# A change to a kernel

A Trainium2 kernel in raw Bass. Each change is traced through the code before it is run; then its result is given, and at the end why.

## The inputs

From the reference program:

~~~python
D_MODEL = 1024
BATCH = 1
SEQ = 512
DEPTH = 2
N_A = DEPTH // 2
N_B = DEPTH - N_A
D_FF = 2816
NORM_EPS = 1e-6
RW_HEAD_DIM = 64
RW_HEADS = D_MODEL // RW_HEAD_DIM
LORA_DECAY = 64
LORA_ICLR = 64
LORA_GATE = 160
RW_GN_EPS = 64e-5
NSA_HEADS = 16
NSA_GROUPS = 4
HEADS_PER_GROUP = NSA_HEADS // NSA_GROUPS
HEAD_DIM = D_MODEL // NSA_HEADS
L_CMP = 32
D_CMP = 16
L_SEL = 64
N_SEL = 16
WINDOW = 512
CMP_HIDDEN = 256
Q_BLK = 32
ROPE_THETA = 10000.0
FORCE_SCORE = 1e6
NEG_INF = -1e30
kernel_name = 'rwkv7_nsa_yoco_macaron'
~~~

The reference program's inputs, by name, type and shape:

~~~text
x: float32 [1, 512, 1024]
norm_ffn1: float32 [2, 1024]
ffn1_w_gate: float32 [2, 1024, 2816]
ffn1_w_up: float32 [2, 1024, 2816]
ffn1_w_down: float32 [2, 2816, 1024]
norm_mix: float32 [2, 1024]
norm_ffn2: float32 [2, 1024]
ffn2_w_gate: float32 [2, 1024, 2816]
ffn2_w_up: float32 [2, 1024, 2816]
ffn2_w_down: float32 [2, 2816, 1024]
rw_mu: float32 [1, 6, 1024]
rw_w_rkv: float32 [1, 3, 1024, 1024]
rw_w0: float32 [1, 1024]
rw_w_lora_a: float32 [1, 1024, 64]
rw_w_lora_b: float32 [1, 64, 1024]
rw_a0: float32 [1, 1024]
rw_a_lora_a: float32 [1, 1024, 64]
rw_a_lora_b: float32 [1, 64, 1024]
rw_g_lora_a: float32 [1, 1024, 160]
rw_g_lora_b: float32 [1, 160, 1024]
rw_k_k: float32 [1, 1024]
rw_k_a: float32 [1, 1024]
rw_r_k: float32 [1, 16, 64]
rw_gn_w: float32 [1, 1024]
rw_gn_b: float32 [1, 1024]
rw_w_o: float32 [1, 1024, 1024]
kv_norm: float32 [1024]
kv_w: float32 [1024, 1536]
kv_k_norm: float32 [3, 64]
cmp_pos_k: float32 [32, 64]
cmp_k_w1: float32 [2048, 256]
cmp_k_w2: float32 [256, 64]
cmp_pos_v: float32 [32, 64]
cmp_v_w1: float32 [2048, 256]
cmp_v_w2: float32 [256, 64]
nsa_w_q: float32 [1, 1024, 1072]
nsa_q_norm: float32 [1, 64]
nsa_w_o: float32 [1, 1024, 1024]
~~~

## The kernel

This version passes the check below. Parts that the changes do not touch are left out, as marked.

~~~python
from contextlib import ExitStack
import numpy as np
import concourse.bass as bass
from concourse import mybir
ALU = mybir.AluOpType
ACT = mybir.ActivationFunctionType
AX = mybir.AxisListType
F32 = mybir.dt.float32
F32R = mybir.dt.float32r
P = 128
T = 512
D = 1024
ND = D // P
# ... lines 14 to 19 left out
def fp(view):
    return view.bitcast(F32)
# ... lines 22 to 61 left out
        def _(sp):
            for sem in s.values():
                sp.sem_clear(sem)
# ... lines 65 to 78 left out
def load_unit(sp, s, core, slot, count, source, cols=None):
# ... lines 80 to 82 left out
def split_unit(dve, s, core, slot, rounds, count, k, m=P, cols=None):
# ... lines 84 to 92 left out
    nc.vector.tensor_tensor(lo, raw, fp(hi), ALU.subtract).then_inc(s["w_ready"], 1)
# ... lines 94 to 107 left out
def sum_squares(core, pool, s, sq="sq", sq_sum="sq_sum"):
    for d in range(ND):
# ... lines 110 to 112 left out
        before = core.sq_sum[:] if d else core.zero[:, 0:1].to_broadcast([P, T])
        core.nc.gpsimd.tensor_tensor(core.sq_sum[:], core.sq[:, d % 2], before, ALU.add).then_inc(s[sq_sum], 1)
    pool.wait_ge(s[sq_sum], ND)
class Norm:
# ... lines 117 to 123 left out
    def scalar(self, act):
        core, s = self.core, self.s
        A = core.nc.scalar.activation
        for d in range(ND):
            A(self.hi[:, d], core.x[:, d], ACT.Copy, scale=self.gain[:, d:d + 1]).then_inc(s["h_hi"], 1)
# ... lines 129 to 131 left out
        A(self.ms[:], self.p_ms[:], ACT.Sqrt, scale=1.0 / D, bias=core.eps[:, 0:1]).then_inc(s["ms"], 1)
    def vector_low(self, dve, tiles):
        for d in tiles:
            dve.wait_ge(self.s["h_hi"], d + 1)
            self.core.nc.vector.scalar_tensor_tensor(out=self.lo[:, d], in0=self.core.x[:, d], scalar=self.gain[:, d:d + 1],
                                                     in1=fp(self.hi[:, d]), op0=ALU.mult, op1=ALU.subtract).then_inc(self.s["h_lo"], 1)
# ... lines 138 to 152 left out
def ffn(core, tag, x_gain, w_gate, w_up, w_down, ahead):
# ... lines 154 to 158 left out
    with ExitStack() as ctx:
        s, sb, ps = open_stage(core, ctx, tag, FFN_SEMS)
        open_ring(core, sb)
        gated = sb("gated", [P, T])
# ... lines 163 to 170 left out
        block = ctx.enter_context(nc.Block())
        @block.sync
        def _(sp):
            unit = 0
            for f0, nf in groups:
                skip = 1 if f0 == 0 else 0
                with sp.Fori(0, nf // 2 - skip) as i:
                    for j in range(4):
                        w = gate if j % 2 == 0 else up
                        src = w[:, :, bass.ds(2 * P * i + (f0 + 2 * skip + j // 2) * P, P)]
                        load_unit(sp, s, core, j, 4 * i + (unit + 4 * skip + j), src)
                unit += 2 * nf
                with sp.Fori(0, ND // 4) as i:
                    for j in range(4):
                        src = down[:, f0:f0 + nf, bass.ds(4 * P * i + j * P, P)]
                        load_unit(sp, s, core, j, 4 * i + (unit + j), src)
                unit += ND
            sp.wait_ge(s["w_ready"], done(unit - 1))
            load_ahead(sp, core, ahead)
        @block.vector
        def _(dve):
# ... lines 192 to 201 left out
            for f0, nf in groups:
# ... lines 203 to 214 left out
                for d in range(ND):
# ... lines 216 to 218 left out
                    nc.vector.scalar_tensor_tensor(out=core.x[:, d], in0=p_down[:, d % 2], scalar=0.5, in1=core.x[:, d],
                                                   op0=ALU.mult, op1=ALU.add).then_inc(s["x_done"], 1)
# ... lines 221 to 270 left out
        def _(act):
            act.sem_inc(s["silu"], 1)
            norm.scalar(act)
            ftile = 0
            for f0, nf in groups:
                with act.Fori(0, nf // 2) as i:
                    for j in range(2):
                        f = 2 * i + (ftile + j)
                        act.wait_ge(s["gate"], f + 1)
                        act.wait_ge(s["act32"], f + 1)
                        nc.scalar.activation(gated[:], gsc[:, j], ACT.Silu).then_inc(s["silu"], 1)
                        act.wait_ge(s["act32"], f + 2)
                        act.sem_inc(s["ready"], 1)
                        nc.scalar.activation(flat(ahi[:, one(2 * i + j)]), act32[:], ACT.Copy).then_inc(s["a_hi"], 1)
                ftile += nf
            square_tiles(core, act, s, ("x_done", 2 + (len(groups) - 1) * ND + 1))
        @block.gpsimd
        def _(pool):
# ... lines 289 to 292 left out
            for f0, nf in groups:
                with pool.Fori(0, nf // 2) as i:
                    for j in range(2):
# ... lines 296 to 299 left out
                        nc.gpsimd.tensor_tensor(act32[:], gated[:], usc[:, j], ALU.mult).then_inc(s["act32"], 1)
                        pool.wait_ge(s["a_hi"], f + 1)
                        pool.sem_inc(s["ready"], 1)
                        nc.gpsimd.tensor_tensor(flat(alo[:, one(2 * i + j)]), act32[:], flat(fp(ahi[:, one(2 * i + j)])),
                                                ALU.subtract).then_inc(s["a_lo"], 1)
# ... lines 305 to 311 left out
def mix_project(core, tag, rkv, lora):
# ... lines 313 to 317 left out
    for name, _, units in PASSES:
# ... lines 319 to 327 left out
    with ExitStack() as ctx:
# ... lines 329 to 339 left out
        block = ctx.enter_context(nc.Block())
# ... lines 341 to 353 left out
        def _(sp):
            for name, _, n in PASSES:
                def load(unit, slot, rounds, e, j):
                    if isinstance(unit, int) and unit < SLOTS:
                        return
                    if name in MAIN:
                        src = wide[MAIN.index(name)][:, :, bass.ds(e * P, P)]
                    else:
                        m = widths[name][j]
                        src = narrow[name].rearrange("(k p) e -> p k e", p=P)[:, :, j * P:j * P + m]
                    load_unit(sp, s, core, slot, unit, src, cols(name, src.shape[2]))
                units_of(sp, name, load, unrolled=True)
            sp.wait_ge(s["w_ready"], done(sum(n for _, _, n in PASSES) - 1))
            load_ahead(sp, core, first_units(ins["rw_w_o"][0]))
        @block.vector
        def _(dve):
# ... lines 370 to 372 left out
            def mix_tile(name, m, slot, d):
# ... lines 374 to 377 left out
                nc.vector.tensor_tensor(dx[slot % 2][:], flat(hd[:, :, 0:T]), flat(hd[:, :, 1:T + 1]),
                                        ALU.subtract).then_inc(s["dx"], 1)
                dve.wait_ge(s["dx"], m + 1)
                dve.wait_ge(s["mix_lo"], m + 1)
                nc.vector.scalar_tensor_tensor(out=mix32[:, slot], in0=dx[slot % 2][:], scalar=mu,
                                               in1=flat(hd[:, :, 1:T + 1]), op0=ALU.mult, op1=ALU.add).then_inc(s["mix32"], 1)
# ... lines 384 to 394 left out
            for name, _, n in PASSES:
                def step(unit, slot, rounds, e, j):
                    m = P if name in MAIN else widths[name][j]
                    if not (isinstance(unit, int) and unit == 0):
                        split_unit(dve, s, core, slot, rounds, unit, ND, m, cols(name, m))
                    for b, other in enumerate(beside.get(name, [])):
                        made = len(beside[name])
                        mix_tile(other, e * made + (began[name] + b), (made * j + b) % 4, e)
                units_of(dve, name, step, unrolled=True)
        @block.scalar
        def _(act):
# ... lines 406 to 408 left out
            nc.scalar.activation(ms[:], p_ms[:], ACT.Sqrt, scale=1.0 / D, bias=core.eps[:, 0:1]).then_inc(s["ms"], 1)
            def round_tile(name, m, slot, d):
                act.wait_ge(s["mix32"], m + 1)
                dst = mhi[:, buf[name], d] if isinstance(d, int) else flat(mhi[:, buf[name], one(d)])
                nc.scalar.activation(dst, mix32[:, slot], ACT.Copy).then_inc(s["mix_hi"], 1)
            for d in range(ND):
                round_tile("r", d, d % 4, d)
            for name, _, n in PASSES:
                def step(unit, slot, rounds, e, j):
# ... lines 418 to 421 left out
                    if name in MAIN:
# ... lines 423 to 425 left out
                        nc.scalar.activation(staged[:, turn], p_out[:, slot], ACT.Copy).then_inc(s["out"], 1)
# ... lines 427 to 429 left out
                    else:
                        m = widths[name][j]
                        act.wait_ge(s["pad"], 1)
                        func = {"lw": ACT.Tanh, "la": ACT.Copy, "lg": ACT.Sigmoid}[name]
                        out = lora["lg"][0:m, j] if name == "lg" else lora["wa"][cols(name, m), 0]
                        nc.scalar.activation(out, p_out[cols(name, m), slot], func).then_inc(s["out"], 1)
                units_of(act, name, step)
# ... lines 437 to 439 left out
        def _(pool):
            pool.sem_inc(s["mix_lo"], 4)
            pool.sem_inc(s["st0"], 16)
            pool.sem_inc(s["st1"], 16)
            def low_tile(name, m, slot, d):
                pool.wait_ge(s["mix_hi"], m + 5)
                if isinstance(d, int):
                    dst, hi = mlo[:, buf[name], d], fp(mhi[:, buf[name], d])
                else:
                    dst, hi = flat(mlo[:, buf[name], one(d)]), flat(fp(mhi[:, buf[name], one(d)]))
                nc.gpsimd.tensor_tensor(dst, mix32[:, slot], hi, ALU.subtract).then_inc(s["mix_lo"], 1)
            for d in range(ND):
                low_tile("r", d, d % 4, d)
            for name in MAIN:
                def step(unit, slot, rounds, e, j):
                    for b, other in enumerate(beside[name]):
                        made = len(beside[name])
                        low_tile(other, e * made + (began[name] + b), (made * j + b) % 4, e)
                units_of(pool, name, step)
        @block.tensor
        def _(pe):
            pe.sem_inc(s["w_free"], SLOTS)
            nc.tensor.matmul(p_ms[:], core.ones[:], core.sq_sum[:], start=True, stop=True).then_inc(s["ms_mm"], 1)
            for name, _, n in PASSES:
                if name in complete:
                    pe.wait_ge(s["mix_lo"], complete[name] + 4)
                def step(unit, slot, rounds, e, j):
                    pe.wait_ge(s["w_ready"], done(unit))
                    pe.wait_ge(s["out"], unit + 1)
                    for k in range(ND):
                        if name == "r" and j == 0:
                            pe.wait_ge(s["mix_lo"], k + 5)
                        mm = three_passes(core, p_out[:, slot], slot, k, mhi[:, buf[name], k], mlo[:, buf[name], k],
                                          k == 0, k == ND - 1)
                    mm.then_inc(s["w_free"], 1)
                units_of(pe, name, step)
    close_stage(core, s)
PAIR_EVENTS = {
# ... lines 478 to 484 stand in the diff
    "chain": 6, "state": 6, "y_mm": 1, "yadd": 1, "cen": 1, "sqy": 1, "dev": 1, "var": 1, "lny": 1, "rs": 1,
    "yn": 2, "gated": 1, "yhi": 1, "pair": 1,
}
C = 64
NC_ = T // C
NT = T // P
KAPPA = float(np.exp(-0.5))
LEVELS = (2, 4, 8, 16, 32)
LN_SCALE = 2.0 ** 16
W0H, A0H, KK, HKA, OKA, RK, GNW, GNB = range(8)
A0, A1, DB, TB, P0, P1, KB, EB = range(8)
def recurrence(core, tag, rkv, lora, yhi, ylo):
    nc, ins = core.nc, core.ins
    with ExitStack() as ctx:
        s, sb, ps = open_stage(core, ctx, tag, list(PAIR_EVENTS) + ["consts", "pv", "zeroed"])
        def at(eng, p, name, k):
            if 0 <= p < ND:
                eng.wait_ge(s[name], p * PAIR_EVENTS[name] + k)
# ... lines 503 to 510 left out
        halves = sb("halves", [P, 1])
        pv = sb("pv", [P, ND, 8])
        r, k, v = row("r"), row("k"), row("v")
        wab, gb = sb("wab", [P, P]), sb("gb", [P, 2, P])
        sg, cum, ce = row("sg"), row("cum"), row("ce")
        cc = cum
        ta = row("ta")
        tw = sg
        ctr, qs = sb("ctr", [P, NC_]), sb("qs", [P, NC_])
        q = [sb(f"q{n}", [P, NC_]) for n in range(4)]
        eex, ep, em = ce, sg, cc
        sqk, kk0, kf, a1 = (row(n) for n in ("sqk", "kk0", "kf", "a1"))
        inv, kp = sqk, kf
        kk, beta = kk0, a1
        rk = core.sq_sum
        bon, gsb = ([row(f"{name}{n}") for n in range(4)] for name in ("bon", "gsb"))
# ... lines 527 to 540 left out
        dev, yn = row("dev"), row("yn")
        bank = ps("bank", [P, 8, T])
        block = ctx.enter_context(nc.Block())
# ... lines 544 to 551 left out
        def parity_banks(banks, span):
            return bank[:, banks, span].rearrange("p b (t c) -> p b t c", c=C)
        quarters = [(b, h) for b in range(2) for h in range(2)]
        def side(h, b):
            return half(b if h == 0 else 1 - b)
        HALF = slice(0, NT * C)
        @block.sync
        def _(sp):
            rows = lambda c, p: rkv[c].rearrange("(e p) t -> e p t", p=P)[p]
# ... lines 561 to 567 stand in the diff
                sp.dma_start(wab[0:C], ins["rw_w_lora_b"][0][:, span]).then_inc(s["wab"], 16)
                sp.dma_start(wab[C:P], ins["rw_a_lora_b"][0][:, span]).then_inc(s["wab"], 16)
                if p == 0:
                    sp.wait_ge(s["zeroed"], 1)
                at(sp, p - 1, "gp", 1)
                sp.dma_start(gb[:, 0], ins["rw_g_lora_b"][0][0:P, span]).then_inc(s["gbl"], 16)
                sp.dma_start(gb[0:32, 1], ins["rw_g_lora_b"][0][P:P + 32, span]).then_inc(s["gbl"], 16)
                at(sp, p - 1, "vturn", 1)
                at(sp, p - 1, "bon", 1)
                sp.dma_start(v[:], rows(2, p)).then_inc(s["lv"], 16)
                at(sp, p - 1, "rk", 1)
                at(sp, p - 1, "tilde", 4)
# ... lines 580 to 586 left out
        def _(pe):
# ... lines 588 to 597 left out
            def gate(p):
                at(pe, p, "gbl", 32)
                at(pe, p, "ta", 1)
# ... lines 601 to 608 left out
            def bonus(p):
                at(pe, p, "rk", 1)
                at(pe, p, "gsb", 1)
                mm(bank[:, P1], core.head_ones[:], rk[:], start=True, stop=True).then_inc(s["bsum"], 1)
            def scores(p):
                A = ar[p % 2]
                at(pe, p, "tilde", 4)
# ... lines 616 to 633 left out
                at(pe, p, "clip", 1)
                at(pe, p, "bon", 1)
# ... lines 636 to 695 left out
            def outer(p):
# ... lines 697 to 716 left out
                at(pe, p + 1, "clip", 1)
                at(pe, p + 1, "bon", 1)
# ... lines 719 to 753 left out
            def step(p):
                ahead = p + 1 < ND
# ... lines 756 to 764 left out
                if ahead:
# ... lines 766 to 771 left out
                if ahead:
# ... lines 773 to 782 left out
                if ahead:
                    values(p + 1)
                product(p, 4)
                if ahead:
# ... lines 787 to 797 left out
            for p in range(ND):
                step(p)
            last = ND - 1
            variance(last - 1)
            for c in range(1, NC_ - 1):
                chain(last, c)
            carried(last, range(1, NC_))
            centered(last)
            variance(last)
        @block.scalar
        def _(act):
            A = nc.scalar.activation
# ... lines 810 to 816 stand in the diff
                at(act, p - 1, "tilde", 4)
                A(tw[:], bank[:, P0], ACT.Tanh, scale=0.5, bias=pv[:, p, W0H:W0H + 1]).then_inc(s["tw"], 1)
                at(act, p, "ap", 1)
# ... lines 820 to 825 stand in the diff
                A(gsb[p % 4][:], bank[:, P1], ACT.Copy).then_inc(s["gsb"], 1)
            def logs(p):
                at(act, p, "clip", 1)
                A(inv[:], sqk[:], ACT.Ln, scale=LN_SCALE).then_inc(s["lnk"], 1)
            def logs_of_output(p):
                if 0 <= p < ND:
                    at(act, p, "var", 1)
                    A(rs, bank[:, EB], ACT.Ln, scale=1.0 / C, bias=core.eps[:, 1:2]).then_inc(s["lny"], 1)
            def roots(p):
                at(act, p, "lnk", 1)
                A(inv[:], inv[:], ACT.Exp, scale=-0.5, bias=half_log[:, 0:1]).then_inc(s["inv"], 1)
            def roots_of_output(p):
                if 0 <= p < ND:
                    at(act, p, "lny", 1)
                    A(rs, rs, ACT.Exp, scale=-0.5).then_inc(s["rs"], 1)
            def decays(p):
                at(act, p, "ce", 1)
                A(eex[:], ce[:], ACT.Exp, scale=-KAPPA).then_inc(s["eex"], 1)
                A(ep[:], cc[:], ACT.Exp, scale=-KAPPA).then_inc(s["ep"], 1)
                A(em[:], cc[:], ACT.Exp, scale=KAPPA).then_inc(s["em"], 1)
                at(act, p, "qsum", 1)
                A(q[p % 4][:], qs[:], ACT.Exp, scale=-KAPPA).then_inc(s["q"], 1)
            def values(p):
                at(act, p, "vturn", 1)
                at(act, p - 2, "within", 1)
                A(line(vtok[p % 2][:]), bank[:, TB], ACT.Copy).then_inc(s["vtok"], 1)
            def turned(p, n):
                at(act, p, "turn", n + 1)
                if n == 0:
                    A(aw[:, :, :, 0], bank[:, TB].rearrange("p (t h c) -> p h t c", t=NT, h=2), ACT.Copy).then_inc(s["tok"], 1)
                else:
                    A(line((btok, ktok)[n - 1][:]), bank[:, TB], ACT.Copy).then_inc(s["tok"], 1)
            def lak_v(p):
                at(act, p, "lakv", 1)
                A(aw[:, :, :, 1], parity_banks(slice(P0, P1 + 1), HALF), ACT.Copy).then_inc(s["aw"], 1)
            def product(p, level):
                at(act, p, "g_mm", level + 1)
                A(blocks[:].rearrange("p h t c -> p h (t c)"), bank[:, A0:A1 + 1, HALF], ACT.Copy).then_inc(s["g"], 1)
            def solved(p):
                at(act, p, "au_mm", 1)
                for h in range(2):
                    A(line(au[h][:]), bank[:, A0 + h], ACT.Copy).then_inc(s["au"], 1)
            def preset(p):
                at(act, p - 1, "au_mm", 1)
                A(factors[:].rearrange("p a h t c -> p (a h t) c"), i64[:].rearrange("p (n c) -> p n c", n=1).to_broadcast([P, 4 * NT, C]),
                  ACT.Copy).then_inc(s["preset"], 1)
            def outer(p):
                at(act, p, "f_mm", 1)
                A(ft[:].rearrange("p (t b) c -> p b t c", b=2), parity_banks(slice(A0, A1 + 1), slice(NT * C, T)), ACT.Copy).then_inc(s["f"], 1)
                at(act, p, "within", 1)
                A(by_parity(ysb), parity_banks(slice(DB, TB + 1), HALF), ACT.Copy).then_inc(s["ysb"], 1)
            def squares(p):
                if 0 <= p < ND:
                    at(act, p, "cen", 1)
                    at(act, p - 1, "yn", 1)
                    A(sqy, bank[:, EB], ACT.Square).then_inc(s["sqy"], 1)
                    A(dev[:], bank[:, EB], ACT.Copy).then_inc(s["dev"], 1)
            def rounded(p):
                if 0 <= p < ND:
                    at(act, p, "gated", 1)
                    A(yhi[:, p], yn[:], ACT.Copy).then_inc(s["yhi"], 1)
            def step(p):
                ahead = p + 1 < ND
                if ahead:
# ... lines 890 to 893 left out
                rounded(p - 3)
                product(p, 1)
                if ahead:
# ... lines 897 to 899 left out
                if ahead:
# ... lines 901 to 905 left out
                if ahead:
# ... lines 907 to 909 left out
                if ahead:
# ... lines 911 to 914 left out
                if ahead:
# ... lines 916 to 918 left out
            act.wait_ge(s["pv"], 2)
# ... lines 920 to 927 left out
            for p in range(ND):
                step(p)
            last = ND - 1
            rounded(last - 2)
            logs_of_output(last - 1)
            roots_of_output(last - 1)
            squares(last)
            rounded(last - 1)
# ... lines 936 to 986 stand in the diff
            TT = V.tensor_tensor
            V.memset(gb[:, 1], 0.0).then_inc(s["zeroed"], 1)
            V.memset(half_log[:], 0.5 * float(np.log(LN_SCALE)))
            V.memset(halves[:], 0.5)
            V.memset(qs[:, NC_ - 1:NC_], 0.0)
            V.memset(resets[:], 1.0).then_inc(s["pv"], 1)
            dve.wait_ge(s["pv"], 1)
            V.memset(resets[:].rearrange("p (c t) -> p c t", t=C)[:, :, 0:1], 0.0)
            for c, name, a in ((W0H, "rw_w0", 0.5), (A0H, "rw_a0", 0.5), (KK, "rw_k_k", 1.0), (HKA, "rw_k_a", 0.5),
                               (RK, "rw_r_k", 1.0), (GNW, "rw_gn_w", 1.0), (GNB, "rw_gn_b", 1.0)):
                V.tensor_scalar(pv[:, :, c], core.vec(name), a, None, ALU.mult)
            V.tensor_scalar(pv[:, :, OKA], core.vec("rw_k_a"), -0.5, 1.0, ALU.mult, ALU.add).then_inc(s["pv"], 1)
            dve.wait_ge(s["pv"], 2)
# ... lines 1000 to 1003 left out
            def key_norm(p):
                at(dve, p, "ssk", 1)
                V.tensor_scalar(sqk[:], bank[:, P0], 1e-24, None, ALU.max).then_inc(s["clip"], 1)
            def sums(p):
                at(dve, p, "sg", 1)
                at(dve, p - 1, "tilde", 4)
                V.tensor_tensor_scan(cum[:], resets[:], sg[:], 0.0, ALU.mult, ALU.add).then_inc(s["cum"], 1)
                at(dve, p, "cum", 1)
                V.tensor_scalar(ctr[:], by_chunk(cum[:])[:, :, C - 1], 0.5, None, ALU.mult).then_inc(s["ctr"], 1)
            def centers(p):
                at(dve, p, "ctr", 1)
                TT(by_chunk(cc[:]), by_chunk(cum[:]), spread(ctr[:]), ALU.subtract).then_inc(s["cc"], 1)
                at(dve, p - 1, "q", 1)
                TT(qs[:, 0:NC_ - 1], ctr[:, 0:NC_ - 1], ctr[:, 1:NC_], ALU.add).then_inc(s["qsum"], 1)
                at(dve, p, "cc", 1)
# ... lines 1019 to 1032 stand in the diff
                TT(ar[p % 2][:, :, 1], tiles(r[:]), tiles(ep[:]), ALU.mult).then_inc(s["tilde"], 1)
            def rows_of_key(p):
                at(dve, p, "em", 1)
                at(dve, p - 1, "turn", 3)
                TT(kt[:], kp[:], em[:], ALU.mult).then_inc(s["tilde"], 1)
                TT(bt[:], beta[:], em[:], ALU.mult).then_inc(s["tilde"], 1)
            def bonus(p):
                at(dve, p, "bsum", 1)
                TT(bon[p % 4][:], bank[:, P1], v[:], ALU.mult).then_inc(s["bon"], 1)
            def scores(p):
                def evict(h):
                    TT(bl[:, h].rearrange("p t a c -> p t (a c)"), tiles(bank[:, A0 + h]), two_masks, ALU.mult).then_inc(s["bl"], 1)
# ... lines 1045 to 1056 left out
            def part(p, level):
                at(dve, p, "bl", 2)
                TT(parts[:, level], bl[:, :, :, 0], merge[:, level].rearrange("p (h t c) -> p h t c", h=1, t=1).to_broadcast([P, 2, NT, C]),
                   ALU.mult).then_inc(s["part"], 1)
            def key_scores(p):
                at(dve, p, "score", 3)
                for h in range(2):
                    TT(kl[:, h].rearrange("p t a c -> p t (a c)"), tiles(bank[:, P0 + h]), two_masks, ALU.mult).then_inc(s["kl"], 1)
            def update(p, level):
                if level < len(LEVELS) - 1:
                    both = factors[:, 0].rearrange("p h t c -> p h (t c)")
                    at(dve, p, "x_mm", level + 1)
                    TT(both, bank[:, A0:A1 + 1, HALF], both, ALU.add).then_inc(s["x"], 1)
                both = factors[:, 1].rearrange("p h t c -> p (h t c)")
                at(dve, p, "xt_mm", level + 1)
                TT(both, bank[:, DB], both, ALU.add).then_inc(s["xt"], 1)
            def outer(p):
                at(dve, p, "f_mm", 1)
                at(dve, p, "f", 1)
                TT(by_parity(rp[:]), parity_banks(slice(A0, A1 + 1), HALF), ar[p % 2][:, :, 1].rearrange("p t (b c) -> p b t c", b=2),
                   ALU.add).then_inc(s["rp"], 1)
                at(dve, p, "z_mm", 1)
                at(dve, p, "q", 1)
                TT(zq[:].rearrange("p (t b) c -> p b t c", b=2), parity_banks(slice(P0, P1 + 1), HALF),
                   q[p % 4][:].rearrange("p (t b a) -> p b t a", b=2, a=1).to_broadcast([P, 2, NT, C]), ALU.mult).then_inc(s["z"], 1)
            def state(p, c):
                if 0 <= p < ND:
# ... lines 1084 to 1086 left out
                    V.scalar_tensor_tensor(out=st[:, c + 1], in0=bank[:, KB, cols(c)], scalar=q[p % 4][:, c:c + 1],
                                           in1=zq[:, c], op0=ALU.mult, op1=ALU.add).then_inc(s["state"], 1)
            def carried(p):
                if 0 <= p < ND:
                    at(dve, p, "ysb", 1)
                    at(dve, p, "y_mm", 1)
                    TT(ysb[:, C:], bank[:, EB, C:], ysb[:, C:], ALU.add).then_inc(s["yadd"], 1)
            def normalized(p):
                if 0 <= p < ND:
                    at(dve, p, "rs", 1)
                    at(dve, p, "dev", 1)
                    at(dve, p - 1, "pair", 1)
                    V.scalar_tensor_tensor(out=yn[:], in0=dev[:], scalar=pv[:, p, GNW:GNW + 1], in1=rs, op0=ALU.mult,
                                           op1=ALU.mult).then_inc(s["yn"], 1)
                    at(dve, p, "yn", 1)
                    V.scalar_tensor_tensor(out=yn[:], in0=yn[:], scalar=pv[:, p, GNB:GNB + 1], in1=bon[p % 4][:], op0=ALU.add,
                                           op1=ALU.add).then_inc(s["yn"], 1)
            def step(p):
                ahead = p + 1 < ND
                scores(p)
# ... lines 1107 to 1112 stand in the diff
                state(p - 1, 2)
                update(p, 1)
                state(p - 1, 3)
                part(p, 3)
# ... lines 1117 to 1122 stand in the diff
                    key_norm(p + 1)
                state(p - 1, 6)
                if ahead:
                    centers(p + 1)
                update(p, 3)
                part(p, 4)
                carried(p - 1)
# ... lines 1130 to 1136 stand in the diff
                    bonus(p + 1)
                    rows_of_key(p + 1)
                outer(p)
# ... lines 1140 to 1157 stand in the diff
    nc = core.nc
    w = weights.rearrange("(k p) e -> p k e", p=P)
    with ExitStack() as ctx:
        s, sb, ps = open_stage(core, ctx, tag, ADD_SEMS)
        open_ring(core, sb)
        p_out = ps("p_out", [P, 2, T])
        block = ctx.enter_context(nc.Block())
        @block.sync
        def _(sp):
            for u in range(SLOTS, ND):
                load_unit(sp, s, core, u % 4, u, w[:, :, u * P:(u + 1) * P])
            sp.wait_ge(s["w_ready"], done(ND - 1))
            load_ahead(sp, core, ahead)
        @block.vector
        def _(dve):
            dve.sem_inc(s["w_ready"], SLOTS)
            dve.sem_inc(s["x_done"], 2)
            for u in range(4):
                split_unit(dve, s, core, u, 0, u, ND)
            for u in range(ND):
                dve.wait_ge(s["w_free"], done(u))
                nc.vector.tensor_tensor(core.x[:, u], core.x[:, u], p_out[:, u % 2], ALU.add).then_inc(s["x_done"], 1)
                if u < ND - 4:
                    split_unit(dve, s, core, u % 4, u // 4 + 1, u + 4, ND)
        @block.tensor
        def _(pe):
            pe.sem_inc(s["w_free"], SLOTS)
            for i in range(ND // 4):
                for j in range(4):
                    pe.wait_ge(s["w_ready"], done(4 * i + j))
                    pe.wait_ge(s["x_done"], 4 * i + (j + 1))
                    for k in range(ND):
                        mm = three_passes(core, p_out[:, j % 2], j, k, yhi[:, k], ylo[:, k], k == 0, k == ND - 1)
                    mm.then_inc(s["w_free"], 1)
        @block.scalar
        def _(act):
            square_tiles(core, act, s, ("x_done", 3))
        @block.gpsimd
        def _(pool):
            sum_squares(core, pool, s)
    close_stage(core, s)
G = 4
KIND = G * C
# ... lines 1201 to 1206 left out
class HeadProjection:
    def __init__(self, core, s, sb, ps, x_gain, weights, units, gains, scale):
        nc = core.nc
        self.core, self.s, self.w, self.units, self.gains, self.scale = core, s, weights.rearrange("(k p) e -> p k e", p=P), units, gains, scale
# ... lines 1211 to 1235 left out
        at = 0
        for u, (kind, m, _, _) in enumerate(self.units):
# ... lines 1238 to 1243 left out
    def vector(self, dve):
        core, s, V = self.core, self.s, self.core.nc.vector
        U = len(self.units)
# ... lines 1247 to 1253 left out
        V.tensor_scalar(self.gain[:], self.gain[:], self.scale, None, ALU.mult).then_inc(s["scaled"], 1)
        self.norm.vector_rstd(dve)
        dve.wait_ge(s["scaled"], 1)
        for u in range(U + 3):
            if self.is_kind(u - 3, "rotate"):
# ... lines 1259 to 1263 left out
                V.tensor_tensor(self.rot[:, r], self.t1[:, r % 2], self.t2[:, r % 2], ALU.add).then_inc(s["rot"], 1)
# ... lines 1265 to 1280 left out
    def tensor(self, pe):
        core, s, T_ = self.core, self.s, self.core.nc.tensor
        U = len(self.units)
# ... lines 1284 to 1321 left out
    def scalar(self, act):
        core, s, A = self.core, self.s, self.core.nc.scalar.activation
        U = len(self.units)
        self.norm.scalar(act)
        for u in range(U + 4):
# ... lines 1327 to 1336 left out
            if self.is_kind(u - 1, "rotate"):
# ... lines 1338 to 1341 left out
                A(self.rs[:, r % 2], self.p_ss[:], ACT.Ln, scale=1.0 / C, bias=core.eps[:, 0:1]).then_inc(s["ln"], 1)
                act.wait_ge(s["ln"], r + 1)
                A(self.rs[:, r % 2], self.rs[:, r % 2], ACT.Exp, scale=-0.5).then_inc(s["rs"], 1)
            if self.is_kind(u - 2, "turn"):
                r = self.index(u - 2)
                act.wait_ge(s["turned"], r + 1)
                A(self.tok[:, r], self.p_swap[:], ACT.Copy).then_inc(s["copied"], 1)
# ... lines 1349 to 1368 left out
def queries(core, tag, gain, weights, q_gain, q_rot, q_plain, gate_logits, ahead):
# ... lines 1370 to 1372 left out
    with ExitStack() as ctx:
        s, sb, ps = open_stage(core, ctx, tag, HEADS_SEMS)
        heads = HeadProjection(core, s, sb, ps, gain, weights, units, [q_gain], C ** -0.5)
        block = ctx.enter_context(nc.Block())
        @block.sync
        def _(sp):
            heads.sync(sp)
            sp.wait_ge(s["w_ready"], done(len(units) - 1))
            load_ahead(sp, core, ahead)
        @block.vector
        def _(dve):
            heads.vector(dve)
        @block.tensor
        def _(pe):
            heads.tensor(pe)
        @block.scalar
        def _(act):
            heads.scalar(act)
            heads.finish(act)
        @block.gpsimd
        def _(pool):
            heads.gpsimd(pool)
    close_stage(core, s)
def shared_kv(core, kv, k_rot, v_tok, k_cmp, v_cmp, ahead):
# ... lines 1397 to 1407 left out
    with ExitStack() as ctx:
# ... lines 1409 to 1413 left out
        NB = G * N_CMP
        tok = [fp(t[:])[:, 0:G] for t in (heads.norm.hi, heads.norm.lo)]
# ... lines 1416 to 1424 left out
        block = ctx.enter_context(nc.Block())
        @block.sync
        def _(sp):
# ... lines 1428 to 1441 left out
            load_ahead(sp, core, ahead)
# ... lines 1443 to 1448 left out
        def _(act):
            heads.scalar(act)
            for which in range(2):
                act.wait_ge(s["h1"], NL * which + NL)
                for t in range(NH):
                    nc.scalar.activation(hid[:, which, t], p_h[:, 2 * which + t, 0:NB], ACT.Gelu_apprx_tanh).then_inc(s["gelu"], 1)
            act.wait_ge(s["c2"], 1)
            nc.scalar.activation(sqc[:], p_o[0:C, 0:NB], ACT.Square).then_inc(s["sqc"], 1)
            act.wait_ge(s["c2"], 2)
            nc.scalar.activation(vc[:], p_h[0:NB, 2, 0:C], ACT.Copy).then_inc(s["vc"], 1)
            act.wait_ge(s["c_ss"], 1)
            nc.scalar.activation(rsc[:], p_ss[0:C, 0:NB], ACT.Ln, scale=1.0 / C, bias=core.eps[0:C, 0:1]).then_inc(s["c_ln"], 1)
            act.wait_ge(s["c_ln"], 1)
            nc.scalar.activation(rsc[:], rsc[:], ACT.Exp, scale=-0.5).then_inc(s["c_rs"], 1)
            heads.finish(act)
# ... lines 1464 to 1492 left out
        def _(dve):
            heads.vector(dve)
            dve.wait_ge(s["pos_turned"], 1)
            nc.vector.tensor_copy(pos[:], p_o[:, 0:2 * NL].rearrange("p (a l) -> p a l", a=2)).then_inc(s["pos_copied"], 1)
            dve.wait_ge(s["pos_copied"], 1)
            dve.wait_ge(s["tok"], 64)
            for n, (which, lp) in enumerate(steps):
                if n >= 4:
                    dve.wait_ge(s["h1"], n - 3)
                src = tok[which][:, :, 2 * lp:2 * lp + CMP_STRIDE * (N_CMP - 1) + 1:CMP_STRIDE]
                nc.vector.tensor_scalar(blk[:, n % 4].rearrange("p (g n) -> p g n", g=G), src,
                                        pos[:, which, lp:lp + 1], None, ALU.add).then_inc(s["blk"], 1)
            dve.wait_ge(s["c_gain"], 16)
            dve.wait_ge(s["c_rs"], 1)
            nc.vector.scalar_tensor_tensor(out=kc[:], in0=p_o[0:C, 0:NB], scalar=c_gain[:, 0:1], in1=rsc[:],
                                           op0=ALU.mult, op1=ALU.mult).then_inc(s["kc"], 1)
        @block.gpsimd
        def _(pool):
            heads.gpsimd(pool)
    close_stage(core, s)
def attention_steps():
    steps, turn = [], None
    for group in range(2):
        for pair in range(2):
# ... lines 1517 to 1524 left out
STEPS = attention_steps()
# ... lines 1526 to 1533 left out
def attention(core, tag, q_plain, q_rot, gate_logits, k_rot, v_tok, k_cmp, v_cmp, yhi, ylo):
    nc, ins = core.nc, core.ins
    U = len(STEPS)
    assert U % 4 == 0
    per_body = {e: sum(st[0] in kinds for st in STEPS) for e, kinds in ATTENTION_EVENTS.items()}
    with ExitStack() as ctx:
        s, sb, ps = open_stage(core, ctx, tag, list(ATTENTION_EVENTS) + ["in0", "in1", "cmp_in0", "cmp_in1", "v_in0", "v_in1", "gl", "consts", "sig", "gt", "gates", "ready",
                                               "split", "rounded"])
        def at(eng, i, name, u):
            kinds = ATTENTION_EVENTS[name]
            whole, u = divmod(u, U)
            count = sum(st[0] in kinds for st in STEPS[:u + 1]) + whole * per_body[name]
            eng.wait_ge(s[name], i * per_body[name] + (per_body[name] + count))
# ... lines 1547 to 1549 left out
        kk = [sb(f"kk{g}", [P, 2, T]) for g in range(2)]
# ... lines 1551 to 1571 left out
        block = ctx.enter_context(nc.Block())
        @block.sync
        def _(sp):
# ... lines 1575 to 1577 left out
            for i in range(2):
                for g in range(2):
                    last = max(u for u, st in enumerate(STEPS) if st[0] != "turn" and st[1] == g)
                    at(sp, i, "o_mm", last - U)
                    it = lambda view: view[one(i)].rearrange
                    keys = k_rot.rearrange("(b e x d) t -> x e d b t", b=2, x=2, d=C)[g][one(i)].rearrange("o d b t -> (o d) b t")
# ... lines 1584 to 1588 left out
                    for h in range(2):
                        sp.dma_start(kk[g][C * h:C * h + C], keys).then_inc(s[f"in{g}"], 16)
# ... lines 1591 to 1599 left out
        def _(pe):
# ... lines 1601 to 1606 left out
            def scores(i, u):
                kind, g, pair, head, t = STEPS[u]
# ... lines 1609 to 1621 left out
                if t == 0:
                    pe.wait_ge(s["split"], 10 * i + (5 * g + 2 * pair + head + 2))
# ... lines 1624 to 1629 left out
            def turn(i, u):
                kind, g, pair, head, t = STEPS[u]
                at(pe, i, "copied_v", u - 1)
                at(pe, i, "copied_a", u - 1)
                if kind == "turn":
                    last = max(w for w in range(U) if STEPS[w] == ("main", g, pair, 1, NT - 1))
# ... lines 1636 to 1650 left out
            def weigh(i, u):
                kind, g, pair, head, t = STEPS[u]
# ... lines 1653 to 1682 left out
        def _(act):
# ... lines 1684 to 1687 left out
            def exps(i, u):
                kind, g, pair, head, t = STEPS[u]
# ... lines 1690 to 1693 left out
                if kind == "cmp":
                    at(act, i, "nmax", u)
                    for t in range(NT):
                        a = A(probs[:, slot, 0, t * N_CMP:(t + 1) * N_CMP], masked[:, slot, t], ACT.Exp,
                              bias=nmax[:, slot, t:t + 1], accum_out=sums[:, u % 4, t:t + 1])
# ... lines 1699 to 1707 left out
            def copy(i, u):
                kind, g, pair, head, t = STEPS[u]
                at(act, i, "turned", u)
                at(act, i, "o_mm", u - 2)
                if kind == "turn":
                    A(flat(yhi[:, one(4 * i + (2 * g + pair))]), bank[:, 4], ACT.Copy).then_inc(s["copied_a"], 1)
                elif kind == "cmp":
                    A(pt[0:N_CMP, u % 2, 0], bank[0:N_CMP, 4], ACT.Copy).then_inc(s["copied_a"], 1)
                else:
                    n = (t + 1) * P
                    A(pt[:, u % 2, 1, 0:n], bank[:, 5, 0:n], ACT.Copy).then_inc(s["copied_a"], 1)
# ... lines 1719 to 1724 left out
        def split_group(eng, unit, n):
# ... lines 1726 to 1729 left out
            unit.tensor_copy(khi[g][:], kk[g][:]).then_inc(s["rounded"], 1)
            eng.wait_ge(s["rounded"], 5 * n + 1)
            unit.tensor_tensor(klo[g][:], kk[g][:], fp(khi[g][:]), ALU.subtract).then_inc(s["split"], 1)
            for h in range(4):
                eng.wait_ge(s["split"], 5 * n + h + 1)
                unit.tensor_copy(q2[g][:, h], qr[g][:, h]).then_inc(s["rounded"], 1)
                eng.wait_ge(s["rounded"], 5 * n + h + 2)
                unit.tensor_tensor(q2[g][C:P, h], qr[g][C:P, h], fp(q2[g][C:P, h]), ALU.subtract).then_inc(s["split"], 1)
        @block.gpsimd
        def _(pool):
            for n in range(1, 4):
                split_group(pool, nc.gpsimd, n)
        @block.vector
        def _(dve):
            V = nc.vector
# ... lines 1745 to 1754 left out
            def maxima(i, u):
                kind, g, pair, head, t = STEPS[u]
# ... lines 1757 to 1760 left out
                if kind == "cmp":
                    V.tensor_tensor(masked[:, slot], bank[:, 2 * slot, 0:NT * N_CMP].rearrange("p (t n) -> p t n", t=NT),
                                    cmp_neg[:], ALU.add).then_inc(s["masked"], 1)
# ... lines 1764 to 1769 left out
            def copy(i, u):
                kind, g, pair, head, t = STEPS[u]
# ... lines 1772 to 1780 left out
            def reciprocals(i, u):
                kind, g, pair, head, t = STEPS[u]
# ... lines 1783 to 1786 left out
            def coefficients(i, u):
                kind, g, pair, head, t = STEPS[u]
# ... lines 1789 to 1794 left out
            def combine(i, u):
                kind, g, pair, head, t = STEPS[u]
# ... lines 1797 to 1837 left out
        block = ctx.enter_context(nc.Block())
        @block.sync
        def _(sp):
            sp.dma_start(core.ident[:], core.consts["c_ident"]).then_inc(s["const"], 16)
            sp.dma_start(core.head_ones[:], core.consts["c_head_ones"]).then_inc(s["const"], 16)
            for name in VECTORS:
                n = int(np.prod(ins[name].shape)) // P
                r = core.row[name]
                shape = ins[name].shape
                src = ins[name]
                axes = " ".join("abcd"[:len(shape)])
                src = src.rearrange(f"{axes} -> ({axes})") if len(shape) > 1 else src
                src = src.rearrange("(r p) -> r p", p=P)
                for tile in range(2):
                    lo, hi = max(r, tile * P), min(r + n, tile * P + P)
                    if lo < hi:
                        sp.dma_start(rows[lo - tile * P:hi - tile * P, tile], src[lo - r:hi - r]).then_inc(s["rows"], 16)
            load_ahead(sp, core, ahead)
            core.row_loads = sum(1 + (core.row[v] < P < core.row[v] + int(np.prod(ins[v].shape)) // P) for v in VECTORS)
        @block.scalar
        def _(act):
            for t in range(nt):
                act.dma_start(tok[:, t], ins["x"].rearrange("b (t p) d -> t p (b d)", p=P)[t]).then_inc(s["x"], 16)
            for d in range(ND):
                act.wait_ge(s["turned"], d + 1)
                nc.scalar.activation(core.x[:, d], turn[:, d % 4], ACT.Copy).then_inc(s["copied"], 1)
            for tile, n in enumerate((P, rest)):
                act.wait_ge(s["turned"], ND + tile + 1)
                nc.scalar.activation(core.vecs[:, tile * P:tile * P + n], turn[:, tile, 0:n], ACT.Copy).then_inc(s["copied"], 1)
        @block.vector
        def _(dve):
            nc.vector.memset(core.ones[:], 1.0)
            nc.vector.memset(core.eps[:, 0:1], EPS)
            nc.vector.memset(core.eps[:, 1:2], GN_EPS)
            nc.vector.memset(core.zero[:], 0.0).then_inc(s["filled"], 1)
        @block.tensor
        def _(pe):
            pe.wait_ge(s["const"], 32)
            pe.wait_ge(s["x"], 16 * nt)
            for d in range(ND):
                if d >= 4:
                    pe.wait_ge(s["copied"], d - 3)
                for t in range(nt):
                    mm = nc.tensor.transpose(turn[:, d % 4, t * P:(t + 1) * P], tok[:, t, d * P:(d + 1) * P], core.ident[:])
                mm.then_inc(s["turned"], 1)
            pe.wait_ge(s["rows"], 16 * core.row_loads)
            for tile, n in enumerate((P, rest)):
                pe.wait_ge(s["copied"], ND - 3 + tile)
                nc.tensor.transpose(turn[:, tile, 0:n], rows[0:n, tile], core.ident[0:n, 0:n]).then_inc(s["turned"], 1)
# ... lines 1887 to 1894 left out
        block = ctx.enter_context(nc.Block())
        steps = [(t, q) for t in range(nt) for q in range(2)]
        @block.tensor
        def _(pe):
            for n, (t, q) in enumerate(steps):
                if n >= 4:
                    pe.wait_ge(s["copied"], n - 3)
                for j in range(4):
                    mm = nc.tensor.transpose(turn[:, n % 4, j * P:(j + 1) * P],
                                             core.x[:, 4 * q + j, t * P:(t + 1) * P], core.ident[:])
                mm.then_inc(s["turned"], 1)
        @block.scalar
        def _(act):
            for n, (t, q) in enumerate(steps):
                act.wait_ge(s["turned"], n + 1)
                nc.scalar.activation(tok[:, t, q * T:(q + 1) * T], turn[:, n % 4], ACT.Copy).then_inc(s["copied"], 1)
        @block.sync
        def _(sp):
            dst = out.rearrange("b (t p) d -> t p (b d)", p=P)
            for t in range(nt):
                sp.wait_ge(s["copied"], 2 * t + 2)
                sp.dma_start(dst[t], tok[:, t]).then_inc(s["out"], 16)
            sp.wait_ge(s["out"], 16 * nt)
def program(nc, ins, consts, out):
    with ExitStack() as ctx:
# ... lines 1920 to 1927 left out
        with ExitStack() as mixing:
            hold = lambda name, shape, dt=F32: mixing.enter_context(nc.sbuf_tensor(name, shape, dt))
            lora = {n: hold(f"lora_{n}", [P, c, T]) for n, c in (("wa", 1), ("lg", 2))}
            mix_project(core, "mix", rkv, lora)
            yhi, ylo = hold("y_hi", [P, ND, T], F32R), hold("y_lo", [P, ND, T], F32R)
# ... lines 1933 to 1940 left out
        with ExitStack() as mixing:
            hold = lambda name, shape, dt=F32: mixing.enter_context(nc.sbuf_tensor(name, shape, dt))
# ... lines 1943 to 1945 left out
            yhi, ylo = hold("o_hi", [P, ND, T], F32R), hold("o_lo", [P, ND, T], F32R)
# ... lines 1947 to 1993 left out
~~~

## The check

Each version is built for the chip and then run in the instruction-level simulator with its race detector on. The run must end, and the outputs must be finite and agree with the reference within bounds. A version can fail by a data race, a semaphore race, a deadlock, NaN or inf, wrong values, a read of memory that it has not written, or a refusal by the build. The simulator fills memory that was never written with NaN and refuses most reads of bytes that still belong to an earlier tile. The race detector takes semaphore waits and drains, with what follows from them, as order. Queue order serves between TensorE's matmuls and transposes, except in the row-tile case below; on another engine it does not order a compute instruction's write after an earlier compute instruction's read, whatever the distance. It also counts as data races, when nothing orders them, two engines on one PSUM bank and 32-partition quadrant, reads included; two matmuls from different row tiles of one tiling mode into one bank and quadrant; and two Pool instructions in which different Q7 cores both read or both write the same 16 partitions, the cores being counted from each operand's start partition. A wait on an engine's compute instruction covers its earlier compute instructions. Most reads of SBUF or PSUM bytes last written under another tensor's name are refused, padding included.

## Change 1, to the kernel above

~~~diff
--- before.py
+++ after.py
@@ -478,7 +478,7 @@
     "lk": 16, "lr": 16, "lv": 16, "wab": 32, "gbl": 32,
     "zp": 1, "ap": 1, "ssk": 1, "gp": 1, "vturn": 1, "bsum": 1,
     "sqk": 1, "tw": 1, "sg": 1, "ta": 1, "gsb": 1, "lnk": 1, "inv": 1, "eex": 1, "ep": 1, "em": 1, "q": 1, "vtok": 1,
-    "pk": 6, "clip": 1, "cum": 1, "ctr": 1, "cc": 1, "ce": 1, "qsum": 1, "rk": 1, "tilde": 4, "bon": 1,
+    "pka": 3, "pkv": 3, "clip": 1, "cum": 1, "ctr": 1, "cc": 1, "ce": 1, "qsum": 1, "rk": 1, "tilde": 4, "bon": 1,
     "score": 3, "bl": 2, "kl": 2, "xin": 4, "part": 5, "turn": 3, "tok": 3, "lakv": 1, "aw": 1,
     "g_mm": 5, "g": 5, "x_mm": 4, "x": 4, "xt_mm": 5, "xt": 5, "au_mm": 1, "au": 2, "preset": 1,
     "rp_mm": 1, "rp": 1, "f_mm": 1, "f": 1, "z_mm": 1, "z": 1, "within": 1, "ysb": 1,
@@ -561,7 +561,8 @@
             def load(p):
                 span = slice(p * P, p * P + P)
                 at(sp, p - 1, "sqk", 1)
-                at(sp, p - 1, "pk", 4)
+                at(sp, p - 1, "pka", 1)
+                at(sp, p - 1, "pkv", 1)
                 sp.dma_start(k[:], rows(1, p)).then_inc(s["lk"], 16)
                 at(sp, p - 1, "zp", 1)
                 at(sp, p - 1, "ap", 1)
@@ -810,7 +811,9 @@
             line = lambda view: view.rearrange("p t c -> p (t c)")
             def key_square(p):
                 at(act, p, "lk", 16)
-                at(act, p - 1, "pk", 5)
+                at(act, p - 1, "pkv", 2)
+                at(act, p - 1, "tilde", 4)
+                A(kk0[:], k[:], ACT.Copy, scale=pv[:, p, KK:KK + 1]).then_inc(s["pka"], 1)
                 A(sqk[:], k[:], ACT.Square, scale=pv[:, p, KK:KK + 1]).then_inc(s["sqk"], 1)
             def rates(p):
                 at(act, p, "zp", 1)
@@ -820,6 +823,9 @@
                 A(ta[:], bank[:, P1], ACT.Tanh, scale=0.5, bias=pv[:, p, A0H:A0H + 1]).then_inc(s["ta"], 1)
                 at(act, p, "tw", 1)
                 A(sg[:], tw[:], ACT.Identity, scale=0.5, bias=halves[:, 0:1]).then_inc(s["sg"], 1)
+                at(act, p, "ta", 1)
+                A(kf[:], ta[:], ACT.Identity, scale=pv[:, p, HKA:HKA + 1], bias=pv[:, p, OKA:OKA + 1]).then_inc(s["pka"], 1)
+                A(a1[:], ta[:], ACT.Identity, scale=0.5, bias=halves[:, 0:1]).then_inc(s["pka"], 1)
             def gate(p):
                 at(act, p, "gp", 1)
                 at(act, p - 4, "gated", 1)
@@ -936,51 +942,6 @@
             logs_of_output(last)
             roots_of_output(last)
             rounded(last)
-        @block.gpsimd
-        def _(pool):
-            G = nc.gpsimd
-            def keys(p):
-                at(pool, p, "lk", 16)
-                at(pool, p - 1, "tilde", 4)
-                G.tensor_scalar(kk0[:], k[:], pv[:, p, KK:KK + 1], None, ALU.mult).then_inc(s["pk"], 1)
-                at(pool, p, "ta", 1)
-                G.tensor_scalar(kf[:], ta[:], pv[:, p, HKA:HKA + 1], pv[:, p, OKA:OKA + 1], ALU.mult, ALU.add).then_inc(s["pk"], 1)
-                G.tensor_scalar(a1[:], ta[:], 0.5, 0.5, ALU.mult, ALU.add).then_inc(s["pk"], 1)
-                at(pool, p, "pk", 2)
-                G.tensor_tensor(kp[:], k[:], kf[:], ALU.mult).then_inc(s["pk"], 1)
-            def rate_keys(p):
-                at(pool, p, "pk", 3)
-                at(pool, p, "inv", 1)
-                G.tensor_tensor(kk[:], kk0[:], inv[:], ALU.mult).then_inc(s["pk"], 1)
-                at(pool, p, "pk", 5)
-                G.tensor_tensor(beta[:], kk[:], a1[:], ALU.mult).then_inc(s["pk"], 1)
-            def gated(p):
-                if 0 <= p < ND:
-                    at(pool, p, "yn", 2)
-                    G.tensor_tensor(yn[:], yn[:], gsb[p % 4][:], ALU.mult).then_inc(s["gated"], 1)
-            def rounded(p):
-                if 0 <= p < ND:
-                    at(pool, p, "yhi", 1)
-                    G.tensor_tensor(ylo[:, p], yn[:], fp(yhi[:, p]), ALU.subtract).then_inc(s["pair"], 1)
-            def step(p):
-                ahead = p + 1 < ND
-                rounded(p - 3)
-                if ahead:
-                    keys(p + 1)
-                    rate_keys(p + 1)
-                gated(p - 2)
-            pool.wait_ge(s["pv"], 2)
-            keys(0)
-            rate_keys(0)
-            for p in range(ND):
-                step(p)
-            last = ND - 1
-            rounded(last - 2)
-            gated(last - 1)
-            rounded(last - 1)
-            gated(last)
-            rounded(last)
-            pool.wait_ge(s["pair"], ND)
         @block.vector
         def _(dve):
             V = nc.vector
@@ -1019,14 +980,31 @@
                 TT(ce[:], cc[:], sg[:], ALU.subtract).then_inc(s["ce"], 1)
             def bonus_terms(p):
                 at(dve, p, "lr", 16)
-                at(dve, p, "pk", 4)
+                at(dve, p, "pkv", 1)
                 at(dve, p - 1, "bsum", 1)
                 V.scalar_tensor_tensor(out=rk[:], in0=r[:], scalar=pv[:, p, RK:RK + 1], in1=kp[:], op0=ALU.mult,
                                        op1=ALU.mult).then_inc(s["rk"], 1)
+            def keys(p):
+                at(dve, p, "pka", 2)
+                TT(kp[:], k[:], kf[:], ALU.mult).then_inc(s["pkv"], 1)
+            def rate_keys(p):
+                at(dve, p, "pka", 3)
+                at(dve, p, "inv", 1)
+                TT(kk[:], kk0[:], inv[:], ALU.mult).then_inc(s["pkv"], 1)
+                at(dve, p, "pkv", 2)
+                TT(beta[:], kk[:], a1[:], ALU.mult).then_inc(s["pkv"], 1)
+            def gated(p):
+                if 0 <= p < ND:
+                    at(dve, p, "yn", 2)
+                    TT(yn[:], yn[:], gsb[p % 4][:], ALU.mult).then_inc(s["gated"], 1)
+            def rounded(p):
+                if 0 <= p < ND:
+                    at(dve, p, "yhi", 1)
+                    TT(ylo[:, p], yn[:], fp(yhi[:, p]), ALU.subtract).then_inc(s["pair"], 1)
             def rows_of_query(p):
                 at(dve, p, "eex", 1)
                 at(dve, p, "ep", 1)
-                at(dve, p, "pk", 6)
+                at(dve, p, "pkv", 3)
                 at(dve, p - 2, "rp", 1)
                 V.scalar_tensor_tensor(out=ar[p % 2][:, :, 0], in0=tiles(kk[:]), scalar=-1.0, in1=tiles(eex[:]), op0=ALU.mult,
                                        op1=ALU.mult).then_inc(s["tilde"], 1)
@@ -1107,6 +1085,7 @@
                 part(p, 0)
                 key_scores(p)
                 part(p, 1)
+                rounded(p - 3)
                 update(p, 0)
                 state(p - 1, 1)
                 part(p, 2)
@@ -1117,6 +1096,7 @@
                 state(p - 1, 4)
                 if ahead:
                     sums(p + 1)
+                    keys(p + 1)
                 update(p, 2)
                 state(p - 1, 5)
                 if ahead:
@@ -1130,7 +1110,9 @@
                 if ahead:
                     bonus_terms(p + 1)
                 normalized(p - 2)
+                gated(p - 2)
                 if ahead:
+                    rate_keys(p + 1)
                     rows_of_query(p + 1)
                 update(p, 4)
                 if ahead:
@@ -1140,18 +1122,25 @@
             key_norm(0)
             sums(0)
             centers(0)
+            keys(0)
             bonus_terms(0)
+            rate_keys(0)
             rows_of_query(0)
             rows_of_key(0)
             bonus(0)
             for p in range(ND):
                 step(p)
             last = ND - 1
+            rounded(last - 2)
             normalized(last - 1)
+            gated(last - 1)
             for c in range(1, NC_ - 1):
                 state(last, c)
             carried(last)
+            rounded(last - 1)
             normalized(last)
+            gated(last)
+            rounded(last)
     close_stage(core, s)
 ADD_SEMS = ["raw0", "raw1", "raw2", "raw3", "w_free", "w_hi", "w_ready", "x_done", "sq", "sq_sum"]
 def project_add(core, tag, yhi, ylo, weights, ahead):
~~~

### Trace

1. The hunks in order.
   - `PAIR_EVENTS`: `"pk": 6` becomes `"pka": 3, "pkv": 3`.
   - SP `load`: the k reload waits `pka` 1 and `pkv` 1 of p-1.
   - ACT `key_square`: new waits `pkv` 2 and `tilde` 4 of p-1, and a write of `kk0`.
   - ACT `rates`: a wait on `ta`, then writes of `kf` and `a1`.
   - The Pool block goes, with its waits on `lk`, `tilde`, `ta`, `inv`, `yn`, `yhi`, `pv` and the final `pair`.
   - DVE: gains `keys`, `rate_keys`, `gated`, `rounded`; `bonus_terms` waits `pkv` 1 and `rows_of_query` waits `pkv` 3.
   - DVE `step`, prologue and tail: calls of those four.

2. Counts. ACT increments `pka` for kk0 (1), kf (2), a1 (3). DVE increments `pkv` for kp (1), kk (2), beta (3). For p=0 the values run 1..3, for p=3 10..12, for p=7 22..24. `at` waits for `p * PAIR_EVENTS[name] + k`: `keys(3)` waits pka 11, which is kf of pair 3. Each semaphore has one incrementing engine in program order, so no wait can be met by a wrong increment. No printed line still names `pk`. Hidden lines cannot be checked.

3. Operands. The new ACT calls read and write SBUF. The scale is a [P,1] slice of `pv` or 0.5, and the bias a [P,1] slice of `pv` or `halves`. The Trainium skill's ScalarE page gives `func(scale * in + bias)` with immediates or per-partition pointers, and lists identity and copy as fillers of every table set. `kf = ta*HKA + OKA` and `a1 = 0.5*ta + 0.5` match the removed formulas. `halves` and `pv` come from DVE before `pv` reaches 2, and ACT runs `act.wait_ge(s["pv"], 2)`. DVE takes only SBUF inputs in the moved operations. No buffer grows.

4. Is `k` safe? ACT waits `lk` before kk0 and sqk. DVE reads k in `keys` with no `lk` wait, but it waits pka 2, posted by ACT after ACT waited `lk`. For the overwrite, `load(p+1)` waits sqk, pka 1 and pkv 1 of p, which are exactly the three readers of k. Ordered both ways.

5. Does ACT overwrite aliases that are still live? `kk, beta = kk0, a1` and `inv, kp = sqk, kf`. `key_square(1)` writes kk0 after tilde 4 of pair 0, that is after `rows_of_key(0)`. By then `rows_of_query(0)` has read kk and bt has read beta. sqk is overwritten after `pkv` 2, the last reader of inv. kf and a1 of pair 1 are written in `rates(1)`, which retains `at(act, p - 1, "tilde", 4)`; `bonus_terms(0)` and kt of pair 0 are earlier on DVE, and a wait on an instruction covers earlier ones. The same holds for pair 4 against 3 and 7 against 6.

6. `ta` has new readers on the engine that writes it. RAW: `at(act, p, "ta", 1)` precedes them. WAR: `A(ta)` of pair p+1 follows kf and a1 of pair p on ACT, and queue order alone does not serve. `rates(p+1)` waits tilde 4 of p; DVE produced that after `rows_of_query(p)` waited pkv 3, and `rate_keys(p)` waited pka 3, which is a1 complete. The chain closes through DVE.

7. DVE self-dependencies. kp to rk: pkv 1. kk to beta: `at(dve, p, "pkv", 2)`. beta to bt, and kk to ar: pkv 3. DVE's write of kp for p+1 after its read of kp for p: `keys(p+1)` waits pka 2 of p+1, posted by ACT after tilde 4 of p. kk and beta are covered by pka 3 likewise. `gated` waits yn 2 before its in-place multiply. `rounded` reads yn and yhi after yhi, and the next `normalized` waits pair. ACT reads yn before yhi is posted, so that overwrite is covered as well. `gsb[p % 4]` was written before ACT rewrites it only after gated of p-4, still posted.

8. Can the single DVE queue lock? Prologue: `key_norm, sums, centers, keys(0)`; kf(0) follows sg(0) on ACT and depends only on ta. `rate_keys(0)` needs inv, which the old `rows_of_query` needed through pk 6 at the same place. Middle trip p=4: `keys(5)` follows `sums(5)`, which already waited sg(5); kf(5) needs nothing further. `rate_keys(5)` stands directly before `rows_of_query(5)`, again with no new need.

9. Does `rounded(p-3)` on DVE block? At p=4 it waits yhi(1). ACT's `rounded(1)` in step 4 waits gated(1), done in DVE step 3 after `normalized(1)`. ACT lines 890 to 893 stand before it and are left out. Whatever leads to `product(p, 0)` cannot need `update(p, 0)`, since x_mm follows g. DVE has already issued `part(p, 0)` and both score evictions before `rounded`. No printed dependency closes a cycle, though the hidden lines leave some doubt.

10. Does the new tilde 4 in `key_square` block ACT? In step p it waits for `rows_of_key(p)`, issued in DVE step p-1 (the prologue for p=0). That needs em(p), from the decays of the previous ACT step, and turn 3 of p-1. The exact call line is hidden, but the old Pool wait and `rates` required the same event.

11. Tail. Step 7 performs rounded(4) and gated(5). Then DVE: rounded(5), normalized(6), gated(6), states, carried(7), rounded(6), normalized(7), gated(7), rounded(7). ACT: rounded(5), roots of 6, squares(7), rounded(6), roots of 7, rounded(7). squares(7) needs cen(7), after carried(7), and DVE does not wait for yhi(6) before carried(7). All eight pairs are written once, without a cycle.

12. `pool.wait_ge(s["pair"], ND)` vanishes, so the last pair increment has no waiter in the block. Is it ordered with the clear in `close_stage` and with the next reader of ylo? The printed first stage ends ACT with the vecs copies and their `copied` increments, with no later printed wait, and later stages read `core.vecs`. That suggests the block end drains, but lines 53 to 64 and the builder's exit are not fully shown. This stays the main doubt, and no printed line turns it into a fault.

13. Weighing. Data hazards, counts and order all close on printed waits. The riskiest new access is ACT's write of `kk0` in `key_square`, closed by `at(act, p - 1, "tilde", 4)`. The remaining risks are the block end without the pair wait and a cycle through hidden ACT lines. The forecast is a pass.

Verdict before the run: it passes the check (chance of passing: 82 in 100).

### Result

The version passed the check. It also gave the right result on a Trainium2 chip.

## Why change 1 passed

A near version deadlocked:

~~~text
DeadlockException: Deadlock detected!
simulate(): machine quiescent with 10 timeline(s) still parked — deadlock:
  Core 0: DVE waits for ACT, ACT waits for PE, PE waits for DVE.
  The program has branches, so an instruction said to be still to come may never run.
  Core 0: DVE is stuck at I-9833 (TensorTensor, kernel.py:1003): yhi_rec (Sem227) is 6 and must be >= 7. ACT I-8956 (Activation, kernel.py:892) would add 1, but comes 3 instructions after I-8952, where ACT is stuck; 1 more instruction would add to it.
[cut]
~~~

From that version to this one:

~~~diff
--- before.py
+++ after.py
@@ -1137,6 +1137,6 @@
             for c in range(1, NC_ - 1):
                 state(last, c)
+            carried(last)
             rounded(last - 1)
-            carried(last)
             normalized(last)
             gated(last)
~~~

The easiest place to break was the tail of the DVE queue. `rounded` used to run on Pool, where in the tail its wait on `yhi` of pair 6 held up, of DVE's work, only `normalized(last)`, which waits for `pair`. It now shares the queue with `carried(last)`, the only source of `yadd` for pair 7. ACT's tail runs `squares(last)` before `rounded(last - 1)`, and `squares` waits `at(act, p, "cen", 1)`, which, by its name, PE's `centered(last)` supplies; its lines are left out. So yhi of pair 6 comes only after cen of pair 7. The passing version issues `carried(last)` first, then `rounded(last - 1)`.

The near version swaps those two calls. `rounded(6)` waits for yhi 6 * 1 + 1 = 7, and the message shows `yhi_rec` at 6, needing 7. The ACT instruction that would add 1 comes 3 instructions after I-8952, where ACT is stuck. That is likely the Square waiting for `cen`. PE likely waits for the `yadd` that DVE has not reached; PE's wait lines are left out. This closes DVE on ACT, ACT on PE, PE on DVE.

The deciding rule comes from the code: a DVE wait may not precede the DVE work its producer needs. The skill pages add that VectorE's queue is strict FIFO, so `carried(last)` cannot pass the wait.

The trace in hindsight. The forecast was right. Step 11 decided it: "DVE does not wait for yhi(6) before carried(7)", with squares(7) needing cen(7). Recounted: pka and pkv reach 24 at pair 7, `keys(3)` waits 11, and the step loop plus tail make 5 + 3 = 8 calls of `rounded` with a pair in range. Step 13 named the `kk0` write as the riskiest access; the near run shows the tail order was at least as exposed. Steps 9, 10 and 12 rested partly on left-out lines. The pass settles their doubts for the simulator: no cycle through hidden ACT lines, and no race at the block end without the `pair` wait. The chip run also gave the right result.

To carry over. When work moves from its own engine's queue into a busy one, follow each moved wait in the prologue, loop and tail to its producer, and check that the producer needs nothing issued later on the receiving queue.
